# A change to a kernel

A Trainium2 kernel in raw Bass. Each change is traced through the code before it is run; then its result is given, and at the end why.

## The inputs

From the reference program:

~~~python
D_MODEL = 1024
BATCH = 1
SEQ = 512
DEPTH = 2
GRID_W = 64
CTX_LEN = 256
D_MIX = D_MODEL
BRANCH_W = D_MIX // 2
A_HEADS = 8
A_QK = BRANCH_W // (2 * A_HEADS)
A_V = 2 * A_QK
CONV_W = 3
C_HEADS = 8
C_HEAD_DIM = BRANCH_W // C_HEADS
NA_KH = 8
NA_KW = 16
D_GROUPS = 8
D_GROUP_W = BRANCH_W // D_GROUPS
Q_BLOCK = 128
ROPE_BASE = 10000.0
EPS = 1e-6
N_EVEN = (DEPTH + 1) // 2
N_ODD = DEPTH // 2
EVEN_IN = 8 * BRANCH_W
ODD_IN = 6 * BRANCH_W
DEPTH_2 = 1
SSD_HEADS = 8
SSD_HEAD_DIM = 64
SSD_D = SSD_HEADS * SSD_HEAD_DIM
SSD_GROUPS = 2
SSD_STATE = 128
SSD_CONV = 4
SSD_CHUNK = 128
SSD_CONV_DIM = SSD_D + 2 * SSD_GROUPS * SSD_STATE
SSD_COLS = SSD_D + SSD_CONV_DIM + SSD_HEADS
RWKV_HEADS = 8
RWKV_HEAD_DIM = 64
RWKV_D = RWKV_HEADS * RWKV_HEAD_DIM
DECAY_LORA = 64
AAA_LORA = 64
GATE_LORA = 128
RWKV_COLS = 3 * RWKV_D + DECAY_LORA + AAA_LORA + GATE_LORA
RWKV_GN_EPS = 64e-5
D_MIX_2 = SSD_D + RWKV_D
D_IN = SSD_COLS + RWKV_COLS
D_FF = 2816
FFN_CONV = 3
NORM_EPS = 1e-6
def setup_inputs(seed=0):
    out = dict(first_inputs(seed))
    for name, value in second_inputs(seed + 1).items():
        if name != "x":
            out[name + "_2"] = value
    return out
def setup_inputs(seed=0):
    import zlib
    import numpy as np
    out = dict(_drawn_inputs(seed))
    spreads = {}
    factors = {'lam_a': 8.0,
     'rpb_c': 6.343,
     'ssd_conv_b_2': 3.525,
     'ssd_d_2': 3.027,
     'rwkv_w2_2': 8.0,
     'rwkv_a0_2': 4.118,
     'rwkv_k_k_2': 3.667,
     'rwkv_k_a_2': 2.803,
     'rwkv_ln_w_2': 3.634,
     'rwkv_ln_b_2': 8.0,
     'ffn_conv_b_2': 3.793}
    for name, (base, spread) in spreads.items():
        noise = np.random.default_rng([zlib.crc32(name.encode()), seed]).standard_normal(out[name].shape)
        drawn = base * np.exp(spread * noise) if base else spread * noise
        out[name] = __import__('jax').numpy.asarray(drawn.astype(out[name].dtype))
    for name, factor in factors.items():
        out[name] = (out[name] * factor).astype(out[name].dtype)
    return out
~~~

## The kernel

This version passes the check below. Parts that the changes do not touch are left out, as marked.

~~~python
import math
from contextlib import ExitStack
import concourse.bass as bass
import numpy as np
from concourse import mybir
F32 = mybir.dt.float32
F32R = mybir.dt.float32r
ALU = mybir.AluOpType
ACT = mybir.ActivationFunctionType
AX = mybir.AxisListType
P = 128
D = 1024
# ... lines 13 to 42 left out
RW_CHUNK = 64
# ... lines 44 to 46 left out
FF_T = D_FF // P
# ... lines 48 to 77 left out
def bank(env, b, width=BANK, at=0):
# ... lines 79 to 83 left out
        self.env, self.prefix, self.offset = env, prefix, offset
# ... lines 85 to 90 left out
class Ring:
    def __init__(self, env, name, source, chunks, parts, ahead=False):
        self.env, self.nc, self.source, self.chunks, self.parts = env, env.nc, source, chunks, parts
# ... lines 94 to 97 left out
        env.raw_count[0] += 16 * ((chunks - 1) // 2)
        env.raw_count[1] += 16 * (chunks // 2 - 1)
# ... lines 100 to 102 left out
    def load(self, sp, c, s):
        sp.wait_ge(self.lo_done, c - 1)
        src = self.source[bass.ds(c, 1)].rearrange("a p k n -> (a p) k n")
        sp.dma_start(self.env.raw[s][:], src).then_inc(self.env.raw_in[s], 16)
    def load_rest(self, sp):
        if self.chunks >= 4:
            with sp.Fori(1, self.chunks // 2) as i:
                for s in range(2):
                    self.load(sp, 2 * i + s, s)
        if self.chunks % 2:
            self.load(sp, self.chunks - 1, 0)
    def prefetch_next(self, sp, following):
        for s in range(2):
            sp.wait_ge(self.lo_done, self.chunks - (self.chunks - 1 - s) % 2)
# ... lines 117 to 119 left out
    def hi(self, act, i, s, freed=None):
        act.wait_ge(self.env.raw_in[s], self.base[s] + 16 + 16 * i)
        if freed is not None:
            act.wait_ge(*freed)
        self.nc.scalar.copy(self.slot(2 * i + s, s)[:, 0], self.env.raw[s][:]).then_inc(self.hi_done, 1)
# ... lines 125 to 131 left out
    def lo(self, eng, c, s, on=None):
# ... lines 133 to 136 left out
    def all_lo(self, pool, first=0):
        with pool.Fori(first, self.chunks // 2) as i:
            for s in range(2):
                self.lo(pool, 2 * i + s, s)
        if self.chunks % 2:
            self.lo(pool, self.chunks - 1, 0)
# ... lines 143 to 154 left out
        env = self.env
# ... lines 156 to 166 left out
def weight_halves(env, name, offsets, order=(0, 1)):
    wide = [env.at(f"{name}_half{i}", [P, 2, KD, BANK], F32R, offset) for i, offset in enumerate(offsets)]
    return wide, [wide[order[c // 2]][:, :, :, c % 2 * CW : (c % 2 + 1) * CW] for c in range(D // CW)]
def split_hi(env, mix, g, t, tok=None):
    tok = env.tok if tok is None else tok
    return env.nc.scalar.copy(tok[:, 0, g * FT : (g + 1) * FT, t * P : (t + 1) * P], mix[g][:, :, t * P : (t + 1) * P])
def split_lo(env, eng, mix, g, t, tok=None):
    tok = env.tok if tok is None else tok
    cols = slice(t * P, (t + 1) * P)
    hi = tok[:, 0, g * FT : (g + 1) * FT, cols].bitcast(F32)
    return eng.tensor_tensor(tok[:, 1, g * FT : (g + 1) * FT, cols], mix[g][:, :, cols], hi, ALU.subtract)
def stage_out(env, name, streams, mix, ring, wide, next_ring, lead, home_free, junk, first_side=0, split_tiles=1, begun=0):
# ... lines 179 to 201 left out
    with nc.Block() as block:
        @block.sync
        def _(sp):
            for s in range(2):
                sp.wait_ge(ring.lo_done, ring.chunks - 1 + s)
                sp.dma_start(env.raw[s][:], next_ring.source[s]).then_inc(env.raw_in[s], 16)
            if begun:
                next_ring.load(sp, 2, 0)
        @block.gpsimd
        def _(pool):
            if not begun:
                ring.lo(pool, 2, 0)
            for s in range(2):
                next_ring.lo(pool, s, s)
        @block.scalar
        def _(act):
# ... lines 218 to 240 left out
            def hi(i):
                act.wait_ge(affine_done, i + 1)
                nc.scalar.copy(part(0, i), back(i)).then_inc(hi_done, 1)
# ... lines 244 to 252 left out
            for i in range(0, tiles, 2):
                if i == tiles - 2:
                    for s in range(2):
                        next_ring.hi(act, 0, s, home_free and (product, home_free))
# ... lines 257 to 270 left out
        def _(pe):
# ... lines 272 to 298 left out
            for n in range(2 * lead_chunks):
                c, f = n // 2, n % 2
                if f == 0:
                    pe.wait_ge(next_ring.lo_done, c + 1)
                pe.wait_ge(added, tiles - 1 + c)
                pe.wait_ge(lo_done, lead_tokens // P)
                for k in range(KD):
# ... lines 306 to 309 left out
                    for i, (wp, tp) in enumerate(PASSES):
                        nc.tensor.matmul(
                            bank(env, n, lead_tokens), next_ring.parts[c][:, wp, k, f * P : (f + 1) * P], env.tok[:, tp, k, 0:lead_tokens],
# ... lines 313 to 366 left out
E_Z, E_G, E_O, E_Q, E_K = range(5)
EVEN_EARLY, EVEN_LATE, EVEN_BEGUN = 8, 6, 2
MOD_FIRST, MOD_LATE, MW = 8, 16, CW // 4
def mod_product(env, b, cond, slot, at=0):
# ... lines 371 to 376 left out
def mod_columns(env, b, mod_row, chunks):
    halves = env.ident[:].rearrange("p (k x) -> p k x", x=2 * 32)
    for i, n in enumerate(chunks):
# ... lines 380 to 391 left out
def load_even_head(eng, head, parts, stack, arrived, which=(0, 1)):
# ... lines 393 to 399 left out
def stage_even_mixer(env, ring, out_ring, wide, pT, vN, taps, homes, mix):
# ... lines 401 to 408 left out
    with ExitStack() as ctx:
# ... lines 410 to 506 left out
        with nc.Block() as block:
            @block.sync
            def _(sp):
# ... lines 510 to 565 left out
                out_ring.load_rest(sp)
# ... lines 567 to 853 left out
            def _(act):
# ... lines 855 to 964 left out
                def between(u):
                    if u < LED:
                        return
                    for c in range(SLICED, ring.chunks):
# ... lines 969 to 1035 left out
            def _(dve):
# ... lines 1037 to 1223 left out
                for u in range(LED, UNITS + 1):
                    unit_steps(u)
                    for c in range(SLICED, ring.chunks):
# ... lines 1227 to 1275 left out
def layer_even(env):
    nc, A = env.nc, env.A
    with ExitStack() as layer:
# ... lines 1279 to 1282 left out
        ring = Ring(env, "even", A["w_in_even"], 8 * BW // CW, env.operands("even", ST), ahead=True)
# ... lines 1284 to 1288 left out
        wide, chunks = weight_halves(env, "out0", (env.parts_at, pT_at + E_Q * group), (1, 0))
        out_ring = Ring(env, "out0", A["w_out"][0], D // CW, chunks, ahead=True)
        env.out_tok = env.at("out0_token_parts", [P, 2, KD, ST], F32R, env.tok_at)
        mix = [pT[:, g * FT : (g + 1) * FT, :] for g in (E_G, E_Z)]
        stage_even_mixer(env, ring, out_ring, wide, pT, vN, taps, homes, mix)
        env.tok = env.out_tok
        env.ring = Ring(env, "odd", A["w_in_odd"], sum(ODD_CHUNKS) + 4, env.chunk_parts("odd"), ahead=True)
# ... lines 1296 to 1302 left out
def stage_odd_proj(env, ring, pT, kT, vN, uN, tables, v_kept):
    nc = env.nc
    ONLY_X, KEYS = ODD_CHUNKS
    with ExitStack() as ctx:
# ... lines 1307 to 1312 left out
        with nc.Block() as block:
            @block.sync
            def _(sp):
                ring.load(sp, 3, 1)
                with sp.Fori(2, ring.chunks // 2) as i:
                    for s in range(2):
                        ring.load(sp, 2 * i + s, s)
# ... lines 1320 to 1338 left out
            def _(pe):
# ... lines 1340 to 1345 left out
                pe.sem_inc(tile_ready, 2)
                for j in (2, 3):
                    tile(j // 2, j % 2, j, None, (x_bank(j),), ((0, S),))
                with pe.Fori(1, ONLY_X // 2) as i:
# ... lines 1350 to 1366 left out
            def _(act):
                with act.Fori(0, (ONLY_X + KEYS) // 2) as i:
# ... lines 1369 to 1376 left out
            def _(dve):
# ... lines 1378 to 1381 left out
                with dve.Fori(1, ONLY_X // 2) as i:
# ... lines 1383 to 1478 left out
def stage_neighbourhood(env, pT, kT, vN, parts, stacks, bias, scored, ring, mix):
# ... lines 1480 to 1485 left out
    with ExitStack() as ctx:
# ... lines 1487 to 1501 left out
        with nc.Block() as block:
            @block.sync
            def _(sp):
# ... lines 1505 to 1514 left out
                ring.load_rest(sp)
# ... lines 1516 to 1624 left out
def layer_odd(env):
    nc, A = env.nc, env.A
    with ExitStack() as layer:
# ... lines 1628 to 1647 left out
        wide, chunks = weight_halves(env, "out1", (weights_at, kT_at))
        ring = Ring(env, "out1", A["w_out"][1], D // CW, chunks, ahead=True)
# ... lines 1650 to 1655 left out
        env.ring = Ring(env, "sec", A["w_in_2"], sum(SECOND_CHUNKS), env.chunk_parts("sec2"), ahead=True)
# ... lines 1657 to 1667 left out
def stage_second(env, ring, pT, mix, pT_at, rest_at, early, dt_consts, feature_consts, loads, W):
# ... lines 1669 to 1671 left out
    with ExitStack() as ctx:
# ... lines 1673 to 1715 left out
        chunks = lambda v: v.rearrange("p f (c j) -> p (f c) j", j=RW_CHUNK)
        gate = lambda t: mix[:, 0:FT, tok(t)]
        with nc.Block() as block:
            @block.sync
            def _(sp):
# ... lines 1721 to 1723 left out
                ring.load(sp, 2, 0)
                for tensor, source in dt_consts:
                    sp.dma_start(tensor, source).then_inc(dt_in, 16)
                for c in range(3, ring.chunks):
                    ring.load(sp, c, c % 2)
# ... lines 1729 to 1735 left out
            def _(pool):
# ... lines 1737 to 1744 left out
                for c in range(2, ring.chunks):
# ... lines 1746 to 1748 left out
                pool.wait_ge(ring.lo_done, ring.chunks)
# ... lines 1750 to 1913 left out
            def _(act):
# ... lines 1915 to 1982 left out
                for r in range(RW_TILES):
                    c = 8 + r // 2
                    if r % 2 and c < ring.chunks:
# ... lines 1986 to 2028 left out
            def _(dve):
# ... lines 2030 to 2100 left out
                def unit_keys(f):
                    if f == 0:
                        dve.wait_ge(ring.lo_done, ring.chunks - 1)
# ... lines 2104 to 2206 left out
def stage_rwkv_features(env, pT, W, G):
# ... lines 2208 to 2217 left out
    chunks = lambda x: x.rearrange("p f (c j) -> p (f c) j", j=RW_CHUNK)
    ends = lambda: W["end"][:].rearrange("p f c -> p (f c)").unsqueeze(2).to_broadcast([P, FT * CHUNKS, RW_CHUNK])
    with nc.Block() as block:
# ... lines 2221 to 2229 left out
            def natural(n):
                if n >= 4:
                    pe.wait_ge(turned_out, n - 3)
                src, t = naturals[n // TX][1], n % TX
                for f in range(FT):
                    out, x = bank(env, n % 4, P, f * P), src[:, f, t * P : (t + 1) * P]
                    if n < TX:
                        m = nc.tensor.matmul(out, x, C2["centre"][:], start=True, stop=True)
                    else:
                        m = nc.tensor.transpose(out, x, env.ident[:])
                m.then_inc(turned, 1)
            for n in range(TX):
                natural(n)
            pe.wait_ge(removal, 2)
            for n in range(TX, 2 * TX):
                natural(n)
            for f in range(FT):
                pe.wait_ge(g_out, f + 1)
                m = nc.tensor.matmul(bank(env, 4 + f), C2["r_k"][:, f, :], rk[:, f, :], start=True, stop=True)
            m.then_inc(bonus_ready, 1)
            for n in range(2 * TX, 4 * TX):
                if n == 2 * TX:
                    pe.wait_ge(ended, 1)
                if n == 3 * TX:
                    pe.wait_ge(ended, 2)
                natural(n)
        @block.vector
        def _(dve):
            nc.vector.scalar_tensor_tensor(
                flat(k)[:, 1 : FT * S], flat(kkn)[:, 1 : FT * S], -1.0, flat(pin)[:, 0 : FT * S - 1], ALU.mult, ALU.mult
            ).then_inc(removal, 1)
            dve.wait_ge(removal, 1)
            nc.vector.tensor_scalar(chunks(k)[:, :, 0:1], chunks(kkn)[:, :, 0:1], -1.0, None, ALU.mult).then_inc(removal, 1)
            nc.vector.tensor_tensor(chunks(ended_b), chunks(bT), ends(), ALU.mult).then_inc(ended, 1)
            nc.vector.tensor_tensor(chunks(ended_k), chunks(kT), ends(), ALU.mult).then_inc(ended, 1)
            nc.vector.tensor_tensor(r, r, pin, ALU.mult)
            dve.wait_ge(bonus_ready, 1)
            dve.wait_ge(turned, TX)
            for f in range(FT):
                nc.vector.tensor_tensor(v[:, f, :], bank(env, 4 + f), v[:, f, :], ALU.mult)
TILES4 = ((0, 0), (0, 1), (1, 0), (1, 1))
DIAGONAL = ((0, 0), (1, 1), (1, 0), (0, 1))
half = lambda c: slice(c * HD, (c + 1) * HD)
def squared_tile(env, G, y, t):
    cols = slice(t * P, (t + 1) * P)
    return env.nc.scalar.activation(squares_of(G)[:, :, cols], y[:, :, cols], ACT.Square)
def squares_of(G):
    return G[:, G_N]
def mixed_part(env, p, i):
    return env.tok[:, p, 0:FT, i * P : (i + 1) * P]
def mixed_lo(env, mixed, i):
    hi = mixed_part(env, 0, i).bitcast(F32)
    return env.nc.gpsimd.tensor_tensor(mixed_part(env, 1, i), mixed[:, :, i * P : (i + 1) * P], hi, ALU.subtract)
def gained(G):
    return G[:, G_V]
def ahead_tile(env, wide, i):
    for k in range(FT):
        for n, (wp, tp) in enumerate(PASSES):
            m = env.nc.tensor.matmul(
                bank(env, 2 * i + 1), env.tok[:, tp, k, i * P : (i + 1) * P], wide[0][:, wp, k, :], start=k == 0 and n == 0, stop=False)
    return m
def stage_out_rest(env, x, gate, gain, mix, ring, wide, next_ring, junk):
    nc = env.nc
    sem = lambda n: env.semaphore(f"out2_{n}")
    mix_hi, mix_lo, product, squared, based, root_ready, gated, added = (
        sem("mix_hi"), sem("mix_lo"), sem("product"), sem("squared"), sem("based"), sem("root"), sem("gated"), sem("added"))
    resquared, reroot, inverse, scaled, turned, affine_done, hi_done, lo_done, step = (
        sem("resquared"), sem("reroot"), sem("inverse"), sem("scaled"), sem("turned"), sem("affine"), sem("hi_done"), sem("lo_done"),
        sem("step"))
    ss = junk[:, D + 2 * P : D + 2 * P + 4 * TX].rearrange("p (t x) -> p t x", x=4)
    y, diag = junk[:, 0:D], [junk[:, D + j * P : D + (j + 1) * P] for j in range(2)]
    out = lambda i: env.PS[:, 2 * i * BANK : (2 * i + 2) * BANK]
    back = lambda i: out(i).rearrange("p (k t) -> p k t", t=P)
    cols = lambda i: slice(i * P, (i + 1) * P)
    part = lambda p, i: env.tok[:, p, :, cols(i)]
    wide_gain = gain.unsqueeze(2).to_broadcast([P, KD, P])
    done = lambda i, h: (0 if h else TX) + i + 1
    with nc.Block() as block:
        @block.sync
        def _(sp):
# ... lines 2310 to 2315 stand in the diff
            for c in range(2, ring.chunks):
                ring.lo(pool, c, c % 2)
            for s in range(2):
                next_ring.lo(pool, s, s)
        @block.scalar
        def _(act):
            def square(i, h):
                n = done(i, h)
                if n > 1:
                    act.wait_ge(squared, n - 1)
                act.wait_ge(product, n)
                nc.scalar.activation(
                    y[:, h * BANK : (h + 1) * BANK], bank(env, 2 * i + h), ACT.Square, scale=D**-0.5, accum_out=ss[:, i, h : h + 1]).then_inc(squared, 1)
            def root(i):
                act.wait_ge(squared, done(i, 0))
                act.wait_ge(based, i + 1)
                nc.scalar.activation(ss[:, i, 1:2], ss[:, i, 1:2], ACT.Sqrt, bias=ss[:, i, 0:1]).then_inc(root_ready, 1)
            def norm(i):
                act.wait_ge(added, i + 1)
                nc.scalar.activation(y, x[:, i, :], ACT.Square, scale=D**-0.5, accum_out=ss[:, i, 2:3]).then_inc(resquared, 1)
                act.wait_ge(resquared, i + 1)
                nc.scalar.activation(ss[:, i, 2:3], ss[:, i, 2:3], ACT.Sqrt, bias=env.eps[:]).then_inc(reroot, 1)
                act.wait_ge(inverse, i + 1)
                if i >= 2:
                    act.wait_ge(turned, i - 1)
                nc.scalar.activation(diag[i % 2], env.ident[:], ACT.Copy, scale=ss[:, i, 2:3]).then_inc(scaled, 1)
            def hi(i):
                act.wait_ge(affine_done, i + 1)
                nc.scalar.copy(part(0, i), back(i)).then_inc(hi_done, 1)
            for i in range(TX):
                nc.scalar.copy(env.tok[:, 0, FT:KD, cols(i)], mix[:, :, cols(i)]).then_inc(mix_hi, 1)
            for i in range(TX):
                square(i, 1)
            for s in range(2):
                next_ring.hi(act, 0, s, (product, TX))
            for i in range(TX):
                square(i, 0)
                root(i)
                if i == 2:
                    hi(1)
                norm(i)
                if i == 1:
                    hi(0)
            hi(2)
            hi(3)
        @block.tensor
        def _(pe):
            def turn(i):
                pe.wait_ge(scaled, i + 1)
                for k in range(KD):
                    m = nc.tensor.matmul(back(i)[:, k, :], x[:, i, k * P : (k + 1) * P], diag[i % 2], start=True, stop=True)
                m.then_inc(turned, 1)
            for i in range(TX):
                pe.wait_ge(mix_lo, i + 1)
                for k in range(FT, KD):
                    for n, (wp, tp) in enumerate(PASSES):
                        m = nc.tensor.matmul(
                            bank(env, 2 * i + 1), env.tok[:, tp, k, cols(i)], wide[0][:, wp, k, :], start=False, stop=k == KD - 1 and n == 2)
                m.then_inc(product, 1)
            pe.wait_ge(ring.lo_done, ring.chunks)
            for i in range(TX):
                for k in range(KD):
                    if i >= 2 and k == 2:
                        turn(i - 2)
                    for n, (wp, tp) in enumerate(PASSES):
                        m = nc.tensor.matmul(
                            bank(env, 2 * i), env.tok[:, tp, k, cols(i)], wide[1][:, wp, k, :], start=k == 0 and n == 0, stop=k == KD - 1 and n == 2)
                m.then_inc(product, 1)
            for n in range(4):
                c, f = n // 2, n % 2
                if f == 0:
                    pe.wait_ge(next_ring.lo_done, c + 1)
                    pe.wait_ge(lo_done, 2)
                for k in range(KD):
                    if (n, k) == (0, FT):
                        turn(TX - 2)
                    if (n, k) == (2, 2):
                        turn(TX - 1)
                    for i, (wp, tp) in enumerate(PASSES):
                        nc.tensor.matmul(
                            bank(env, n, LEAD), next_ring.parts[c][:, wp, k, f * P : (f + 1) * P], env.tok[:, tp, k, 0:LEAD],
# ... lines 2397 to 2448 left out
def stage_rwkv_core(env, pT, W, G, mixed, y, ring, wide, loads):
    nc, C2 = env.nc, env.C2
    PAIRS = 2 * TX
    with ExitStack() as ctx:
# ... lines 2453 to 2483 left out
        with nc.Block() as block:
# ... lines 2485 to 2663 left out
            def _(sp):
# ... lines 2665 to 2668 left out
                ring.load_rest(sp)
# ... lines 2670 to 2718 left out
                        dve.wait_ge(state_ready, c)
                        for h in range(2):
                            new = pT[half(h), 0:FT, c * HD : (c + 1) * HD]
                            got = env.PS[half(h), h * BANK : h * BANK + 256].rearrange("p (f l) -> p f l", l=HD)
                            nc.vector.tensor_tensor(states[(c + 1) % 2][half(h)], got, new, ALU.add).then_inc(state_out, 1)
                    if c % 2 == 0:
                        output(c // 2 - 1)
                output(TX - 1)
def stage_rwkv_post(env, pT, W, G, y, mixed, ring, wide):
    nc, C2 = env.nc, env.C2
    old = env.retired(ring)
    with ExitStack() as ctx:
        sem = lambda name: env.semaphore("rwp_" + name)
        var = ctx.enter_context(nc.sbuf_tensor("rwp_var", [P, P], F32))
        squared, sums_ready, var_ready, root_ready, inverse_ready, spread_ready, normed, weighted, mixed_done = (
            sem("squared"), sem("sums"), sem("var"), sem("root"), sem("inverse"), sem("spread"), sem("normed"), sem("weighted"), sem("mixed_done"))
        with nc.Block() as block:
            @block.tensor
            def _(pe):
                for j in range(TX):
                    if j == TX - 1:
                        pe.wait_ge(squared, 1)
                    for f in range(FT):
                        m = nc.tensor.matmul(
                            bank(env, 0, P)[32 * j : 32 * (j + 1), :], C2["head"][:, f, :], squares_of(G)[:, f, j * P : (j + 1) * P],
                            start=f == 0, stop=f == FT - 1)
                m.then_inc(sums_ready, 1)
                ahead_tile(env, wide, TX - 2)
                pe.wait_ge(inverse_ready, 1)
                for f in range(FT):
                    for j in range(TX):
                        rows = slice(32 * j, 32 * (j + 1))
                        m = nc.tensor.matmul(bank(env, 2 * j, P, f * P), C2["spread"][rows, f, :], var[rows, :], start=True, stop=True)
                m.then_inc(spread_ready, 1)
                for i in range(TX - 2):
                    pe.wait_ge(mixed_done, i + 1)
                    ahead_tile(env, wide, i)
            @block.vector
            def _(dve):
                def weight(f):
                    nc.vector.tensor_tensor(y[:, f, :], y[:, f, :], gained(G)[:, f, :], ALU.mult).then_inc(weighted, 1)
                dve.wait_ge(sums_ready, 1)
                nc.vector.tensor_scalar(var[:], bank(env, 0, P), 1.0 / HD, RWKV_GN_EPS, ALU.mult, ALU.add).then_inc(var_ready, 1)
                weight(0)
                dve.wait_ge(root_ready, 1)
                nc.vector.reciprocal(var[:], var[:]).then_inc(inverse_ready, 1)
                for f in range(1, FT):
                    weight(f)
                dve.wait_ge(spread_ready, 1)
                for f in range(FT):
                    dve.wait_ge(weighted, f + 1)
                    for j in range(TX):
                        tile = y[:, f, j * P : (j + 1) * P]
                        nc.vector.tensor_tensor(tile, tile, bank(env, 2 * j, P, f * P), ALU.mult).then_inc(normed, 1)
                for f in range(FT):
                    dve.wait_ge(normed, TX * (f + 1))
                    nc.vector.tensor_tensor(y[:, f, :], y[:, f, :], pT[:, T_V + f, :], ALU.add)
            @block.scalar
            def _(act):
                squared_tile(env, G, y, TX - 1).then_inc(squared, 1)
                act.wait_ge(var_ready, 1)
                nc.scalar.activation(var[:], var[:], ACT.Sqrt).then_inc(root_ready, 1)
                for s in range(2):
                    ring.hi(act, 1, s)
            @block.gpsimd
            def _(pool):
                for i in range(TX - 2):
                    mixed_lo(env, mixed, i).then_inc(mixed_done, 1)
                for handle in old:
                    pool.sem_clear(handle)
    env.release(old)
def stage_ffn_up(env, ring, down_ring, fT, yb, taps, conv_b):
    nc, A = env.nc, env.A
    with ExitStack() as ctx:
        sem = lambda name: env.semaphore("ffu_" + name)
        ready, based, conv_done, gated, product_done, hi_done, lo_done, step = (
            sem("ready"), sem("based"), sem("conv"), sem("gated"), sem("product"), sem("f_hi"), sem("f_lo"), sem("step"))
        LOOPS = FF_T // 2
        col = lambda n: bass.ds(n, 1)
        f_part = lambda part, n: fT[:, part, col(n), :].rearrange("p a t -> p (a t)")
# ... lines 2799 to 2806 stand in the diff
                for s in range(2):
                    down_ring.lo(pool, s, s)
            @block.tensor
            def _(pe):
                for s in range(2):
                    pe.wait_ge(ring.lo_done, s + 1)
                    for half in range(2):
                        m = ring.transposed(s, half, (bank(env, 2 * s + half, S - LEAD, LEAD),), ((LEAD, S),))
                    m.then_inc(ready, 1)
                with pe.Fori(1, LOOPS) as i:
                    for s in range(2):
                        n = 2 * i + s
                        pe.wait_ge(ring.lo_done, n + 1)
                        pe.wait_ge(conv_done, n + 1)
                        for half in range(2):
                            m = ring.transposed(s, half, (bank(env, 2 * s + half),), ((0, S),))
                        m.then_inc(ready, 1)
                pe.wait_ge(down_ring.lo_done, 1)
                pe.wait_ge(lo_done, 2 + 2)
                for t in EARLY_DOWN:
                    if t < 2:
                        pe.wait_ge(conv_done, FF_T + t + 1)
                    down_tile(env, down_ring, fT, 0, t)
            @block.scalar
            def _(act):
                def pair(n, s, i, more):
                    act.wait_ge(ready, n + 1)
                    if more:
                        ring.hi(act, i + 1, s)
                    else:
                        down_ring.hi(act, 0, s)
                    act.wait_ge(lo_done, n + 1)
                    for half in range(2):
                        tap = taps[:, half, col(n), 2:3].rearrange("p a b -> p (a b)")
                        nc.scalar.activation(
                            yb[:, s, half, :], bank(env, 2 * s + half), ACT.Identity, bias=conv_b[:, half, col(n)], scale=tap).then_inc(based, 1)
                    act.wait_ge(conv_done, n + 3)
                    nc.scalar.activation(yb[:, s, 0, :], yb[:, s, 0, :], ACT.Silu).then_inc(gated, 1)
                    act.wait_ge(product_done, n + 1)
                    nc.scalar.copy(f_part(0, n), yb[:, s, 0, :]).then_inc(hi_done, 1)
                for s in range(2):
                    pair(s, s, 0, True)
                with act.Fori(1, LOOPS - 1) as i:
                    for s in range(2):
                        pair(2 * i + s, s, i, True)
                for s in range(2):
                    pair(FF_T - 2 + s, s, None, False)
            @block.vector
            def _(dve):
                dve.sem_inc(conv_done, 2)
                dve.sem_inc(lo_done, 2)
                with dve.Fori(0, LOOPS) as i:
                    st = Steps(dve, step, 4 * i)
                    for s in range(2):
                        n = 2 * i + s
                        dve.wait_ge(based, 2 * n + 2)
                        for back in (1, 2):
                            for half in range(2):
                                tap = taps[:, half, col(n), 2 - back : 3 - back].rearrange("p a b -> p (a b)")
                                out = yb[:, s, half, back:S]
                                m = nc.vector.scalar_tensor_tensor(out, bank(env, 2 * s + half, S - back), tap, out, ALU.mult, ALU.add)
                                if back == 1:
                                    st.inc(m)
                            if back == 1:
                                dve.wait_ge(step, st.base + st.n)
                        m.then_inc(conv_done, 1)
                        dve.wait_ge(gated, n + 1)
                        dve.wait_ge(conv_done, n + 3)
# ... lines 2875 to 2881 stand in the diff
        wp, tp = PASSES[n]
        w = ring.parts[c % 2][:, wp].rearrange("p k n -> p (k n)").rearrange("p (r n) -> p r n", r=2)
        m = env.nc.tensor.matmul(
            bank(env, 2 * t + h), fT[:, tp, 2 * c + r, t * P : (t + 1) * P], w[:, r, h * BANK : (h + 1) * BANK],
            start=c + r + n == 0, stop=c == FF_T // 2 - 1 and r == 1 and n == 2)
        if by_half and (r, n, h) == (1, 2, 0):
            by_half(m)
    return m
def stage_ffn_down(env, ring, fT, gate, Y, store):
    nc, A = env.nc, env.A
    with ExitStack() as ctx:
        sem = lambda name: env.semaphore("ffd_" + name)
        ss = ctx.enter_context(nc.sbuf_tensor("ffd_ss", [P, TX, 2], F32))
        multiplied, half_ready, squared, mean_ready, root_ready, updated, half_updated, step = (
            sem("multiplied"), sem("half_ready"), sem("squared"), sem("mean"), sem("root"), sem("updated"), sem("half_updated"), sem("step"))
        LOOPS, LAST = FF_T // 4, TX - 1
        CHUNKS_DOWN = FF_T // 2
        total = lambda t: env.PS[:, 2 * t * BANK : (2 * t + 2) * BANK]
        cols = lambda h: slice(h * BANK, (h + 1) * BANK)
# ... lines 2901 to 2907 stand in the diff
                for h in range(2):
                    sp.wait_ge(half_updated, h + 1)
                    store(sp, LAST, cols(h))
            @block.gpsimd
            def _(pool):
# ... lines 2913 to 2923 stand in the diff
                    for t in range(LAST):
                        m = down_tile(env, ring, fT, c, t)
                        if c == CHUNKS_DOWN - 1:
                            m.then_inc(multiplied, 1)
                down_tile(env, ring, fT, CHUNKS_DOWN - 2, LAST)
# ... lines 2929 to 2944 stand in the diff
                    root(t)
                act.wait_ge(updated, LAST - 1)
                for h in range(2):
                    act.wait_ge(half_ready, h + 1)
                    nc.scalar.activation(
                        Y[:, LAST % 2, cols(h)], bank(env, 2 * LAST + h), ACT.Square, scale=D**-0.5, accum_out=ss[:, LAST, h : h + 1]).then_inc(squared, 1)
                act.wait_ge(squared, TX + 1)
                root(LAST)
            @block.vector
            def _(dve):
                st = Steps(dve, step)
                for t in range(LAST):
                    s = ss[:, t, 0:1]
                    dve.wait_ge(squared, t + 1)
                    nc.vector.tensor_scalar(s, s, EPS, None, ALU.add).then_inc(mean_ready, 1)
                    dve.wait_ge(root_ready, t + 1)
                    st.link(nc.vector.reciprocal(s, s))
                    st.link(nc.vector.scalar_tensor_tensor(Y[:, t % 2, :], total(t), s, gate, ALU.mult, ALU.mult))
                    nc.vector.tensor_tensor(env.X[:, t, :], env.X[:, t, :], Y[:, t % 2, :], ALU.add).then_inc(updated, 1)
                s = ss[:, LAST, 1:2]
                dve.wait_ge(updated, LAST)
                for h in range(2):
                    dve.wait_ge(squared, LAST + h + 1)
                    st.inc(nc.vector.tensor_tensor(Y[:, 1 - LAST % 2, cols(h)], bank(env, 2 * LAST + h), gate[:, cols(h)], ALU.mult))
                    if h == 0:
                        nc.vector.tensor_scalar(ss[:, LAST, 0:1], ss[:, LAST, 0:1], EPS, None, ALU.add).then_inc(mean_ready, 1)
                dve.wait_ge(root_ready, TX)
                st.link(nc.vector.reciprocal(s, s))
                for h in range(2):
                    x, y = env.X[:, LAST, cols(h)], Y[:, 1 - LAST % 2, cols(h)]
                    nc.vector.scalar_tensor_tensor(x, y, s, x, ALU.mult, ALU.add).then_inc(half_updated, 1)
ROWS2 = ("dt_bias", "a_log", "ssd_d")
SHAPES2 = {
    "upto": [P, P], "ones": [P, P], "centre": [P, P], "reset": [P, S], "masks": [P, 5, HD], "level": [P, LEVELS, HD], "eye": [P, HD],
    "head": [P, FT, 32], "spread": [P, FT, P],
    "lora": [P, BW], "g2": [P, BW], "ssd_taps": [P, 8, 4], "ssd_conv_b": [P, 8], "mu": [P, RW_TILES],
    "w0": [P, FT], "a0": [P, FT], "k_k": [P, FT], "k_a": [P, FT], "r_k": [P, FT, P], "ssd_norm": [P, FT],
    "dt_bias": [P, TH], "a_log": [P, TH], "ssd_d": [P, BW], "ln_w": [P, FT], "ln_b": [P, FT],
}
def layer_second(env):
    nc, A = env.nc, env.A
    with ExitStack() as block2:
        top = nc.sbuf_base
        with ExitStack() as mixers:
            sb = lambda name, shape: mixers.enter_context(nc.sbuf_tensor("mix_" + name, shape, F32))
            post_mix = sb("post_mix", [P, D])
            mix_at = nc.sbuf_base
            mix = sb("mix", [P, KD, S])
            pT_at = nc.sbuf_base
            pT = sb("pT", [P, 22, S])
            env.C2 = {n: sb(n, s) for n, s in SHAPES2.items()}
            ends = Region(env, "b2", top + 8 * FF_T * S)
            post_ffn, taps, conv_b = ends("post_ffn", [P, D]), ends("ffn_taps", [P, 2, FF_T, 3]), ends("ffn_conv_b", [P, 2, FF_T])
            row = lambda name, source: source.partition_broadcast(P) if name in ROWS2 else source
            const = lambda names: [(env.C2[name][:], row(name, A["c2_" + name])) for name in names]
            EARLY, DT = ("mu", "ssd_taps", "ssd_conv_b"), ("a_log", "upto", "dt_bias", "ones")
            FEATURES = "lora", "reset", "k_k", "w0", "a0", "k_a", "head", "spread"
            loads = const(["ssd_d", "ssd_norm"]) + const(n for n in env.C2 if n not in EARLY + DT + FEATURES + ("ssd_d", "ssd_norm"))
            loads += [(post_mix[:], A["post_mix"].partition_broadcast(P))]
            late_loads = [(taps[:], A["ffn_taps"]), (conv_b[:], A["ffn_conv_b"]), (post_ffn[:], A["post_ffn"].partition_broadcast(P))]
            W = {"end": sb("end", [P, FT, CHUNKS]), "less_ka": sb("less_ka", [P, FT]), "norm": sb("norm", [P, P])}
            held = Region(env, "rwf", (nc.sbuf_usable_end - 12 * FT * S) // 32 * 32)
            W |= {name: held(name, [P, FT, S])[:] for name in ("inv", "a", "pin")}
            W |= {name: w[:].rearrange("p k n -> p (k n)").rearrange("p (f t) -> p f t", t=S) for name, w in zip(("rk", "kkn"), env.raw)}
            stage_second(env, env.ring, pT, mix, pT_at, mix_at + 4 * FT * S, const(EARLY), const(DT), const(FEATURES), loads, W)
            region = Region(env, "rw", env.tok_at)
            G, W["g"] = region("chunks", [P, 9, TX, BW]), region("g", [P, FT, S])
            stage_rwkv_features(env, pT, W, G)
            y = mix[:, FT:KD, :]
            wide, chunks = weight_halves(env, "out2", (env.tok_at + 8 * KD * S, pT_at))
            ring = Ring(env, "out2", A["w_out_2"], D // CW, chunks, ahead=True)
            env.operands("ffn", S)
            stage_rwkv_core(env, pT, W, G, mix[:, 0:FT, :], y, ring, wide, late_loads)
            stage_rwkv_post(env, pT, W, G, y, mix[:, 0:FT, :], ring, wide)
            junk = pT[:, 16:20, :].rearrange("p f t -> p (f t)")
            env.ring = Ring(env, "ffu", A["ffn_up"], FF_T, env.chunk_parts("ffu"), ahead=True)
            stage_out_rest(env, env.X, post_mix[:], env.pre_ffn[:], y, ring, wide, env.ring, junk)
        fT = env.at("ffn_f_parts", [P, 2, FF_T, S], F32R, top)
        yb = env.at("ffn_conv", [P, 2, 2, S], F32, env.tok_at + 8 * KD * S)
        down = A["ffn_down"].rearrange("c p r n -> c p (r n)").rearrange("c p (k n) -> c p k n", n=CW)
        down_ring = Ring(env, "ffd", down, FF_T // 2, env.chunk_parts("ffd"), ahead=True)
        stage_ffn_up(env, env.ring, down_ring, fT, yb, taps, conv_b)
        stage_ffn_down(env, down_ring, fT, post_ffn[:], yb[:].rearrange("p b h t -> p b (h t)"), env.store)
def build_program(nc, A, out):
    env = Env()
    env.nc, env.A = nc, A
    env.stage_semaphores = []
    with ExitStack() as ctx:
        sb = lambda name, shape: ctx.enter_context(nc.sbuf_tensor(name, shape, F32))
        env.PS = ctx.enter_context(nc.psum_tensor("banks", [P, 8 * BANK], F32))
        x_at = -(-nc.sbuf_base // 32) * 32
        env.X = sb("resid_x", [P, TX, D])
        env.ident = sb("identity", [P, P])
        env.gain = sb("gain", [P, 2, KD, 2])
        env.shift = sb("shift", [P, 2, KD, 2])
        env.neg_lam = sb("neg_lam", [P, 1])
        env.subln = sb("subln_col", [P, 1])
        env.eps = sb("eps", [P, 1])
        env.pre2, env.pre_ffn = sb("pre_mix", [P, KD]), sb("pre_ffn", [P, KD])
        env.raw_at = nc.sbuf_base
        env.raw = [sb(f"weight_chunk{s}", [P, KD, CW]) for s in range(2)]
        env.raw_in = [ctx.enter_context(nc.semaphore(f"weight_chunk_in{s}")) for s in range(2)]
        env.raw_count = [0, 0]
        env.even_stacked = [ctx.enter_context(nc.semaphore(f"even_stacked{s}")) for s in range(2)]
        env.bias_in = ctx.enter_context(nc.semaphore("na_bias_in"))
        env.odd_stacked = [ctx.enter_context(nc.semaphore(f"odd_stacked{s}")) for s in range(2)]
        env.tok_at = nc.sbuf_base
        sb("operand_home", [P, 2 * KD * ST + 4 * KD * CW])
        env.parts_at = env.tok_at + 8 * KD * ST
# ... lines 3054 to 3065 left out
        env.store = store
# ... lines 3067 to 3195 left out
~~~

## The check

Each version is built for the chip and then run in the instruction-level simulator with its race detector on. The run must end, and the outputs must be finite and agree with the reference within bounds. A version can fail by a data race, a semaphore race, a deadlock, NaN or inf, wrong values, a read of memory that it has not written, or a refusal by the build. The simulator fills memory that was never written with NaN and refuses most reads of bytes that still belong to an earlier tile.

## Change 1, to the kernel above

~~~diff
--- before.py
+++ after.py
@@ -2310,6 +2310,7 @@
             for s in range(2):
                 sp.wait_ge(ring.lo_done, ring.chunks - 1 + s)
                 sp.dma_start(env.raw[s][:], next_ring.source[s]).then_inc(env.raw_in[s], 16)
+            next_ring.load(sp, 2, 0)
         @block.gpsimd
         def _(pool):
             pool.wait_ge(mix_lo, TX)
@@ -2799,8 +2800,12 @@
         with nc.Block() as block:
             @block.sync
             def _(sp):
-                ring.load_rest(sp)
+                ring.load(sp, 3, 1)
+                with sp.Fori(2, ring.chunks // 2) as i:
+                    for s in range(2):
+                        ring.load(sp, 2 * i + s, s)
                 ring.prefetch_next(sp, down_ring)
+                down_ring.load(sp, 2, 0)
             @block.gpsimd
             def _(pool):
                 ring.all_lo(pool, 1)
@@ -2875,7 +2880,7 @@
                         nc.vector.tensor_tensor(yb[:, s, 0, :], yb[:, s, 0, :], yb[:, s, 1, :], ALU.mult).then_inc(product_done, 1)
                         dve.wait_ge(hi_done, n + 1)
                         nc.vector.tensor_tensor(f_part(1, n), yb[:, s, 0, :], f_part(0, n).bitcast(F32), ALU.subtract).then_inc(lo_done, 1)
-EARLY_DOWN = 2, 3, 0
+EARLY_DOWN = 2, 3, 0, 1
 def down_tile(env, ring, fT, c, t, by_half=False):
     order = [(r, n, h) for r in range(2) for n in range(3) for h in range(2)]
     for r, n, h in sorted(order, key=lambda x: x[2]) if by_half else order:
@@ -2901,7 +2906,11 @@
         with nc.Block() as block:
             @block.sync
             def _(sp):
-                ring.load_rest(sp)
+                ring.load(sp, 3, 1)
+                with sp.Fori(2, ring.chunks // 2) as i:
+                    for s in range(2):
+                        ring.load(sp, 2 * i + s, s)
+                ring.load(sp, ring.chunks - 1, 0)
                 for t in range(LAST):
                     sp.wait_ge(updated, t + 1)
                     store(sp, t, slice(0, D))
@@ -2913,11 +2922,10 @@
                 ring.all_lo(pool, 1)
             @block.tensor
             def _(pe):
-                for c in range(CHUNKS_DOWN - 2):
+                for c in range(1, CHUNKS_DOWN - 2):
                     pe.wait_ge(ring.lo_done, c + 1)
                     for t in range(TX):
-                        if c or t not in EARLY_DOWN:
-                            m = down_tile(env, ring, fT, c, t)
+                        m = down_tile(env, ring, fT, c, t)
                     m.then_inc(multiplied, 1)
                 for c in (CHUNKS_DOWN - 2, CHUNKS_DOWN - 1):
                     pe.wait_ge(ring.lo_done, c + 1)
@@ -2929,16 +2937,18 @@
                 down_tile(env, ring, fT, CHUNKS_DOWN - 1, LAST, lambda m: m.then_inc(half_ready, 1)).then_inc(half_ready, 1)
             @block.scalar
             def _(act):
-                with act.Fori(1, LOOPS) as i:
+                ring.hi(act, 1, 0)
+                ring.hi(act, 1, 1, (multiplied, 1))
+                with act.Fori(2, LOOPS) as i:
                     for s in range(2):
-                        ring.hi(act, i, s, (multiplied, 2 * i + s - 1))
-                ring.hi(act, LOOPS, 0, (multiplied, 2 * LOOPS - 1))
+                        ring.hi(act, i, s, (multiplied, 2 * i + s - 2))
+                ring.hi(act, LOOPS, 0, (multiplied, 2 * LOOPS - 2))
                 def root(t):
                     act.wait_ge(mean_ready, t + 1)
                     r = ss[:, t, 1:2] if t == LAST else ss[:, t, 0:1]
                     nc.scalar.activation(r, r, ACT.Sqrt, bias=ss[:, t, 0:1] if t == LAST else 0.0).then_inc(root_ready, 1)
                 for t in range(LAST):
-                    act.wait_ge(multiplied, CHUNKS_DOWN - 1 + t)
+                    act.wait_ge(multiplied, CHUNKS_DOWN - 2 + t)
                     if t >= 2:
                         act.wait_ge(updated, t - 1)
                     nc.scalar.activation(Y[:, t % 2, :], total(t), ACT.Square, scale=D**-0.5, accum_out=ss[:, t, 0:1]).then_inc(squared, 1)
~~~

### Trace

1. The hunks in order.
 - `stage_out_rest`, sync: one extra `next_ring.load(sp, 2, 0)`; touches `raw[0]`, `raw_in[0]`, and a wait on the ffu ring's `lo_done`.
 - `stage_ffn_up`, sync: `load_rest` becomes `load(3, 1)` plus `Fori(2, ring.chunks // 2)`; after `prefetch_next`, `down_ring.load(sp, 2, 0)`.
 - `EARLY_DOWN` gains t=1, so PE writes banks 2 and 3 early.
 - `stage_ffn_down`, sync: `load(3, 1)`, the Fori from 2, then the last chunk.
 - `stage_ffn_down`, PE: c starts at 1 and the skip is gone; `multiplied` loses one increment.
 - `stage_ffn_down`, scalar: `hi(1, 0)` without a freed wait, `hi(1, 1)` on `multiplied` 1, and the other thresholds one lower, including the first Square wait.

2. Load in `stage_out_rest`. `load` does `sp.wait_ge(self.lo_done, c - 1)`, here lo_done >= 1, then writes `raw[0]`. Could chunk 0 still be read there? The pool runs `next_ring.lo(pool, s, s)` for s=0 and 1, so lo_done 1 means that chunk 0's low part is finished. The low part is formed from the chunk and its high part; the body of `lo` is left out, but `split_lo` shows the same subtraction. Act's `next_ring.hi(act, 0, s, (product, TX))` precedes it, and its wait on `raw_in[0]` was met before this new increment could occur. `raw[1]` may still be in use by `lo(pool, 1, 1)`, but the new DMA writes only `raw[0]`. What it waits for needs from SP only the prefetches, which come earlier on SP, so no cycle forms. The same call stands in `stage_out` under `if begun:`, with the matching `ring.load(sp, 3, 1)` start in `stage_odd_proj`.

3. Load counts in `stage_ffn_up`: the ffu ring has FF_T = 22 chunks. Chunks 0 and 1 are prefetched and 2 is the new one. `load(3, 1)` waits for lo_done 2. The Fori runs i=2..10: 4 (lo_done 3), 5 (4), a middle 12 (11), and 20 (19) and 21 (20). All 22 are loaded once each, 11 per slot. Since 22 is even, the omitted odd tail is not needed. `raw_count` in the constructor gains 16*10 on each slot, which agrees with ten loads after the first. Act's hi for chunk 2 waits for base+32 on `raw_in[0]`, which is the second load whichever block issued it. The DMA may be in flight over the block boundary; only `raw_in` consumers look at its bytes.

4. `prefetch_next`: s=0 waits for 22 - 21%2 = 21, s=1 for 22 - 0 = 22. Then `down_ring.load(sp, 2, 0)` waits for down lo_done 1. Act issues `down_ring.hi(act, 0, s)` in the last two pairs and the pool runs `down_ring.lo(pool, s, s)`. Does that chain need anything later on SP? It needs the two prefetches, which come earlier on SP. There is no deadlock, and `raw[0]` is free when chunk 2 arrives.

5. PE tile t=1. `bank(env, 2 * t + h, ...)` gives banks 2 and 3, which unit n=21 (s=1) uses. The guard is `pe.wait_ge(conv_done, FF_T + t + 1)` = 24. DVE does `sem_inc(conv_done, 2)` and then one increment per n, so 24 arrives exactly after n=21's last `scalar_tensor_tensor` from PSUM. Could Act still be reading bank 2 or 3? DVE waited for `based` 44 before that, so Act's Identity reads have completed. The Trainium skill's PSUM page makes engines sharing a bank and quadrant collide; here the semaphores separate them. VectorE is strict FIFO, and the m carrying the increment is the last PSUM read.

6. Operands of t=1: fT blocks 0 and 1, guarded by `lo_done` 4 (2 seeded plus n=0 and 1), and down chunk 0 by `down_ring.lo_done` 1. Act's last pairs do not need PE beyond `ready` 22, issued earlier, so conv_done 24 is reachable.

7. Accumulation: `start=c + r + n == 0` clears banks 2 and 3 once at c=0, separately for each h. In `stage_ffn_down` c starts at 1 with start false. Does any matmul hit those banks in between? On PE, t=1 is the last item of `stage_ffn_up`, and `stage_ffn_down` begins with c=1. Tiles 0, 2 and 3 at c=0 were already in the early list. So every (c, t) occurs once.

8. Unguarded `ring.hi(act, 1, 0)` writes slot 0 while PE's c=0 read it at the end of the previous block. Is there an order? The passing code depends on completion across Blocks: in `stage_rwkv_post`, `squared_tile(env, G, y, TX - 1)` is Act's first instruction with no wait, though core's DVE wrote y, and PE reads `squares_of(G)` for earlier tiles with no wait either. A block boundary therefore orders work across engines. All four c=0 tiles are now in the earlier block, so slot 0 is free. Before the change tile 1 was not, which explains the removed wait.

9. `multiplied`, run by hand. CHUNKS_DOWN = 11; c=1..8 increment to 1..8, so the value after chunk c is c. Act: chunk 3 needs c=1 and waits for 1. i=2: chunk 4 waits for 2, chunk 5 for 3. i=4: chunk 8 waits for 6, chunk 9 for 7. LOOPS = 5: chunk 10 waits for 8, i.e. c=8 finished with slot 0. Each threshold names exactly the last reader of its slot. At c=10, tiles t=0,1,2 raise it to 9, 10, 11; the Square waits for CHUNKS_DOWN - 2 + t = 9, 10, 11. Tile LAST of chunk 9 comes late from slot 1, which chunk 10 does not touch. `half_ready` is unchanged.

10. Loads in `stage_ffn_down`: 3, then 4..9 (i=2..4), then 10 into slot 0 on lo_done 9. With 0, 1 and 2 earlier, that is 11 loads: 6 on slot 0 and 5 on slot 1. The pool's `all_lo(pool, 1)` covers 2..10 as before, and hi issues 2..10 in order. PE at c=1 waits for lo_done 2, already reached. Lo of chunk 2 into slot 0 cannot outrun PE either, by step 8.

11. Forecast: nothing found stays open. The riskiest access is the unguarded `hi(1, 0)` over slot 0, closed by the block boundary now that `EARLY_DOWN = 2, 3, 0, 1` moves every c=0 reader ahead of it; next is banks 2 and 3, closed by conv_done 24. All shifted counts agree, so a pass is expected.

Verdict before the run: it passes the check (chance of passing: 92 in 100).

### Result

The version passed the check. It also gave the right result on a Trainium2 chip.

## Why change 1 passed

A near version failed with a semaphore race:

~~~text
SemaphoreRace: PE (I-14476) increments semaphore 109:ffd_multiplied from 1 to 2 and is not ordered after Activation (I-14935)'s wait for it >= 1, which can be met by DVE (I-14969) (incremented it to 1) and also by this update: on hardware the wait may pass after either.
~~~

From that version to this one:

~~~diff
--- before.py
+++ after.py
@@ -2938,8 +2938,10 @@
             @block.scalar
             def _(act):
-                with act.Fori(1, LOOPS) as i:
+                ring.hi(act, 1, 0)
+                ring.hi(act, 1, 1, (multiplied, 1))
+                with act.Fori(2, LOOPS) as i:
                     for s in range(2):
-                        ring.hi(act, i, s, (multiplied, 2 * i + s - 1))
-                ring.hi(act, LOOPS, 0, (multiplied, 2 * LOOPS - 1))
+                        ring.hi(act, i, s, (multiplied, 2 * i + s - 2))
+                ring.hi(act, LOOPS, 0, (multiplied, 2 * LOOPS - 2))
                 def root(t):
                     act.wait_ge(mean_ready, t + 1)
@@ -2947,5 +2949,5 @@
                     nc.scalar.activation(r, r, ACT.Sqrt, bias=ss[:, t, 0:1] if t == LAST else 0.0).then_inc(root_ready, 1)
                 for t in range(LAST):
-                    act.wait_ge(multiplied, CHUNKS_DOWN - 1 + t)
+                    act.wait_ge(multiplied, CHUNKS_DOWN - 2 + t)
                     if t >= 2:
                         act.wait_ge(updated, t - 1)
@@ -2961,5 +2963,4 @@
             @block.vector
             def _(dve):
-                dve.sem_inc(multiplied, 1)
                 st = Steps(dve, step)
                 for t in range(LAST):
~~~

The change moves the last c=0 tile of the down product, t=1, into `stage_ffn_up`, where the other three already were, so `stage_ffn_down` begins at c=1 and `multiplied` loses one increment. The easiest place to break was the numbering of that semaphore against Act's waits.

The near version kept the old thresholds (`2 * i + s - 1`, `CHUNKS_DOWN - 1 + t`) and made up the missing count with `dve.sem_inc(multiplied, 1)`. Its first wait, for >= 1, was then meant to be met by DVE's increment. PE's increment for a finished chunk comes from another engine with no order between the two. The message says so: PE raises `ffd_multiplied` from 1 to 2, unordered after Act's wait for >= 1, which DVE or PE could meet. The rule: an increment that a wait does not count, but that could also meet it, must be ordered after that wait or after the increments that it counted.

The passing version drops the DVE increment, so `m.then_inc(multiplied, 1)` on PE is the only kind of increment. It takes the wait off the first call, `ring.hi(act, 1, 0)`, and lowers the rest by one: `(multiplied, 1)`, `2 * i + s - 2`, `2 * LOOPS - 2`, `CHUNKS_DOWN - 2 + t`. Slot 0 is free for that unguarded write because c=0's tiles ended in the earlier Block; that the Block boundary orders engines is inferred from passing code.

The trace in hindsight. The forecast was right. Step 9 decided it: with CHUNKS_DOWN 11, c=1 to 8 raise `multiplied` to 1 to 8, chunk 3 waits for 1, chunk 10 for 8, and the Squares for 9, 10 and 11; the recount agrees. It checked values and slots, but did not say that PE is the sole incrementer, the property whose loss broke the near version.

Step 8 inferred the Block ordering from other passing stages, and the result supports it here. Step 2 rested partly on the left-out body of `lo`, and step 3 on left-out lines around `raw_count`; the pass settles both doubts for this program.

To carry over. When an early piece of work leaves a counted loop, lower every wait threshold by the dropped increment, or fill the gap ahead of the loop from the engine that makes the later increments, as `pe.sem_inc(tile_ready, 2)` does in `stage_odd_proj`, and check that each increment that a wait does not count, but that could also meet it, is ordered after that wait or after the increments that it counts; filling the gap from another engine gave a semaphore race here.
